# A change to a kernel

A Trainium2 kernel in Tile. Each change is traced through the code before it is run; then its result is given, and at the end why.

## The inputs

From the reference program:

~~~python
D_MODEL = 1024
BATCH = 1
SEQ = 2048
DEPTH = 1
CHUNK = 64
N_MIXERS = 2
N_POOL_LAYERS = (DEPTH + N_MIXERS - 1) // N_MIXERS
N_GLA_LAYERS = DEPTH // N_MIXERS
POOL_WIDTH = D_MODEL
POOL_WINDOWS = (2, 4, 8, 16)
POOL_GROUPS = len(POOL_WINDOWS)
POOL_GROUP_DIM = POOL_WIDTH // POOL_GROUPS
GLA_HEADS = 4
GLA_KEY_WIDTH = D_MODEL // 2
GLA_VALUE_WIDTH = D_MODEL
GLA_HEAD_K = GLA_KEY_WIDTH // GLA_HEADS
GLA_HEAD_V = GLA_VALUE_WIDTH // GLA_HEADS
GLA_GATE_RANK = 16
GLA_GATE_NORMALIZER = 16.0
GLA_IN_WIDTH = 2 * GLA_KEY_WIDTH + 2 * GLA_VALUE_WIDTH + GLA_GATE_RANK
RMS_EPS = 1e-6
GRID_W = 64
NA_W = D_MODEL // 2
NA_HEAD_DIM = 64
NA_HEADS = NA_W // NA_HEAD_DIM
NA_KH = 8
NA_KW = 16
ML_W = D_MODEL // 2
ML_HEADS = 4
ML_HEAD_DIM = ML_W // ML_HEADS
MIX_W = NA_W + ML_W
ML_CHUNK = 64
CONV_W = 5
EPS = 1e-6
IN_SPLITS = (NA_W,) * 4 + (ML_W,) * 5 + (ML_HEADS,) * 4
IN_W = 4 * NA_W + 5 * ML_W + 4 * ML_HEADS
_drawn_inputs = setup_inputs
def setup_inputs(seed=0):
    out = dict(first_inputs(seed))
    for name, value in second_inputs(seed + 1).items():
        if name != "x":
            out[name + "_2"] = value
    return out
def setup_inputs(seed=0):
    import zlib
    import numpy as np
    out = dict(_drawn_inputs(seed))
    spreads = {}
    factors = {'norm_w': 3.917,
     'pool_group_b': 5.295,
     'final_norm_w': 2.858,
     'b_ada_2': 4.042,
     'norm_w_2': 2.854,
     'conv_b_2': 64.0,
     'rpb_2': 8.0,
     'ml_norm_w_2': 3.64}
    for name, (base, spread) in spreads.items():
        noise = np.random.default_rng([zlib.crc32(name.encode()), seed]).standard_normal(out[name].shape)
        drawn = base * np.exp(spread * noise) if base else spread * noise
        out[name] = __import__('jax').numpy.asarray(drawn.astype(out[name].dtype))
    for name, factor in factors.items():
        out[name] = (out[name] * factor).astype(out[name].dtype)
    return out
~~~

## The kernel

This version passes the check below. Parts that the changes do not touch are left out, as marked.

~~~python
from contextlib import ExitStack, contextmanager
import numpy as np
import concourse.bass as bass
from concourse import mybir
F32 = mybir.dt.float32
F32R = mybir.dt.float32r
I32 = mybir.dt.int32
AF = mybir.ActivationFunctionType
ALU = mybir.AluOpType
PSUM = bass.MemoryType.PSUM
DRAM = bass.MemoryType.DRAM
T = 2048
D = 1024
HT = 1024
NEG = -1.0e30
EPS = 1e-6
EMC = 4.0 * float(np.sqrt(128.0))
V_NW, V_GB, V_PS, V_FW, V_NW2, V_FN2 = 0, 8, 16, 24, 32, 40
V_BADA = 48
V_BIN = 72
V_CW = 96
V_CB = 136
V_MLN = 144
NV = 148
C_ID, C_MF, C_MB, C_CORR = 0, 128, 256, 384
C_CM = 384 + 64
NCST = C_CM + 80
CM_COLS = ([i * 128 for i in range(8)] + [1536 + i * 128 for i in range(4)]
           + [2048 + i * 128 for i in range(8)] + [4096 + i * 128 for i in range(4)])
CMQ, CMK, CMZ, CMM, CMY = 0, 4, 8, 12, 20
KR0 = (0, 4, 12, 20)
NKR = (12, 16, 16, 12)
KC0 = (0, 8, 24, 40)
KCW = (24, 32, 32, 24)
CC = (0, 1, 1, 2)
CCW = (24, 32, 24)
def body(nc, tc, a, out):
    ctx = ExitStack()
    def pool(name, **k):
        return ctx.enter_context(tc.tile_pool(name=name, **k))
    cp = pool("const", bufs=1)
    wp = pool("wts", bufs=2)
    dp = pool("dram", bufs=1, space=DRAM)
    pacc = pool("pacc", bufs=2, space=PSUM)
    pps = pool("pps", bufs=1, space=PSUM)
    def acc():
        return pacc.tile([128, 512], F32, name="acc", tag="acc")
    @contextmanager
    def prio(base):
        old = tc.cur_priority
        tc.cur_priority = base
        yield
        tc.cur_priority = old
    def ps(tag="ps"):
        return pps.tile([128, 512], F32, name="ps", tag=tag, bufs={"ps": 3, "nst": 2, "no": 1}[tag])
    vec = cp.tile([128, NV], F32, name="vec")
    nc.sync.dma_start(vec, a["vec"])
    cst = cp.tile([128, NCST], F32, name="cst")
    nc.sync.dma_start(cst, a["cst"])
    ident = cst[:, C_ID:C_ID + 128]
    ones = cp.tile([128, 128], F32, name="ones")
    nc.vector.memset(ones, 1.0)
    def col(c, n=1):
        return vec[:, c:c + n]
    d_wp = [dp.tile([128, 8, 128], F32, name=f"d_wp{j}") for j in range(8)]
    d_h = [[dp.tile([128, HT], F32, name=f"d_h{n}_{x}") for x in range(2)] for n in range(8)]
    d_qk = [dp.tile([128, T], F32, name=f"d_qk{i}") for i in range(8)]
    d_z = [[dp.tile([128, HT], F32, name=f"d_z{i}_{x}") for x in range(2)] for i in range(8)]
    d_ml = dp.tile([8, 128, T], F32, name="d_ml")
    d_nv = dp.tile([T, 512], F32, name="d_nv")
    d_vw = [dp.tile([32, KCW[x], 512], F32, name=f"d_vw{x}") for x in range(4)]
    d_mv = dp.tile([T, 512], F32, name="d_mv")
    d_mo = dp.tile([T, 512], F32, name="d_mo")
    d_r = [dp.tile([128, T], F32, name=f"d_r{i}") for i in range(4)]
    d_rm = dp.tile([4, 128, T], F32, name="d_rm")
    d_h1 = [dp.tile([128, 512], F32, name=f"d_h1_{c}") for c in range(16)]
    d_hs = dp.tile([T, 512], F32, name="d_hs")
    d_ui = dp.tile([128, 2, 128], F32, name="d_ui")
    d_f = [dp.tile([128, HT], F32, name=f"d_f{n}") for n in range(8)]
    d_dc = dp.tile([128, 1], F32, name="d_dc")
    d_ti = [dp.tile([8, 16, 23, CCW[x]], F32, name=f"d_ti{x}") for x in range(3)]
    d_tf = [dp.tile([8, 16, 15, CCW[x]], F32, name=f"d_tf{x}") for x in range(3)]
    mod = cp.tile([128, 24], F32, name="mod")
    cs = cp.tile([128, 8], F32, name="cs")
    def split(hi, lo, src):
        nc.scalar.copy(hi, src)
        nc.vector.tensor_tensor(out=lo, in0=src, in1=hi.bitcast(F32), op=ALU.subtract)
    def load_w(src, width=128, kparts=8):
        n = kparts * width
        raw = wp.tile([128, n], F32, name="wraw", tag="wraw", bufs=1)
        nc.sync.dma_start(raw, src)
        w = wp.tile([128, 2, kparts, width], F32R, name="whl", tag="whl")
        split(w[:, 0].rearrange("p k n -> p (k n)"), w[:, 1].rearrange("p k n -> p (k n)"), raw)
        return w
    def proj_ko(w, xs):
        ps_ = [acc(), acc()]
        for k in range(8):
            for b in range(2):
                s = slice(b * 512, b * 512 + 512)
                nc.tensor.matmul(ps_[b], w[:, 0, k], xs[k][:, 0, s], start=(k == 0), stop=False)
                nc.tensor.matmul(ps_[b], w[:, 0, k], xs[k][:, 1, s], start=False, stop=False)
                nc.tensor.matmul(ps_[b], w[:, 1, k], xs[k][:, 0, s], start=False, stop=(k == 7))
        return [(ps_[b], slice(b * 512, b * 512 + 512)) for b in range(2)]
    def proj_cm(w, xs):
        for b in range(2):
            p = acc()
            s = slice(b * 512, b * 512 + 512)
            for k in range(8):
                nc.tensor.matmul(p, w[:, 0, k], xs[k][:, 0, s], start=(k == 0), stop=False)
                nc.tensor.matmul(p, w[:, 0, k], xs[k][:, 1, s], start=False, stop=False)
                nc.tensor.matmul(p, w[:, 1, k], xs[k][:, 0, s], start=False, stop=(k == 7))
            yield p, s
    def rsqrt(pool_, v, shape, tag, last=None):
        y = pool_.tile(shape, F32, name=tag + "y", tag=tag + "y")
        t = pool_.tile(shape, F32, name=tag + "t", tag=tag + "t")
        yi = y.bitcast(I32)
        nc.vector.tensor_scalar(out=yi, in0=v.bitcast(I32), scalar1=1, scalar2=None, op0=ALU.logical_shift_right)
        nc.vector.tensor_scalar(out=yi, in0=yi, scalar1=-1.0, scalar2=float(0x5F3759DF), op0=ALU.mult, op1=ALU.add)
        for it in range(3):
            nc.vector.scalar_tensor_tensor(out=t, in0=y, scalar=-0.5, in1=y, op0=ALU.mult, op1=ALU.mult)
            nc.vector.tensor_tensor(out=t, in0=t, in1=v, op=ALU.mult)
            nc.vector.scalar_tensor_tensor(out=last if (last is not None and it == 2) else y, in0=t, scalar=1.5,
                                           in1=y, op0=ALU.add, op1=ALU.mult)
        return y if last is None else last
    def token_sums(sq, n=8):
        p = acc()
        for b in range(n):
            nc.tensor.matmul(p[:, b:b + 1], sq[:, b * 128:b * 128 + 128], ones[:, 0:1], start=True, stop=True)
        return p[:, 0:n]
    def bcast(pool_, r, dst, n=8):
        for b0 in range(0, n, 4):
            p = acc()
            for b in range(b0, b0 + 4):
                dg = pool_.tile([128, 128], F32, name="dg", tag="dg")
                nc.vector.tensor_scalar(out=dg, in0=ident, scalar1=r[:, b:b + 1], scalar2=None, op0=ALU.mult)
                nc.tensor.matmul(p[:, (b - b0) * 128:(b - b0) * 128 + 128], ones, dg, start=True, stop=True)
            nc.scalar.copy(dst[:, b0 * 128:b0 * 128 + 512], p)
    def fold(g):
        u = [bigt(), bigt()]
        gw = bigt(512).rearrange("p (c n) -> p c n", c=2)
        for c in range(2):
            nc.sync.dma_start(u[c], a["uT"][g * 2 + c])
            nc.sync.dma_start(gw[:, c], a["gw"][g * 2 + c])
        st = [bigt().rearrange("p (k n) -> p k n", n=256) for _ in range(2)]
        for k2 in range(4):
            p = ps()
            for kk in range(2):
                k = k2 * 2 + kk
                for c in range(2):
                    nc.tensor.matmul(p[:, kk * 256:kk * 256 + 256], u[c][:, k * 128:k * 128 + 128], gw[:, c],
                                     start=(c == 0), stop=(c == 1))
            nc.vector.tensor_copy(st[k2 // 2][:, (k2 % 2) * 2:(k2 % 2) * 2 + 2].rearrange("p k n -> p (k n)"), p)
        for c in range(2):
            for x in range(2):
                nc.sync.dma_start(d_wp[g * 2 + c][:, 4 * x:4 * x + 4], st[x][:, :, c * 128:c * 128 + 128])
    def ada_start(ct):
        nc.sync.dma_start(ct, bass.AP(tensor=a["c"].tensor, offset=0, ap=[[0, 128], [1, D]]))
        nc.scalar.activation(out=ct, in_=ct, func=AF.Silu)
    def ada_rows(j, ct, w):
        nc.sync.dma_start(w, a["wada"][j])
        nc.vector.tensor_tensor_reduce(out=w, in0=w, in1=ct, scale=1.0, scalar=0.0, op0=ALU.mult,
                                       op1=ALU.add, accum_out=mod[:, j:j + 1])
    def ada_end():
        nc.vector.tensor_tensor(out=mod, in0=mod, in1=col(V_BADA, 24), op=ALU.add)
        nc.vector.scalar_tensor_tensor(out=cs, in0=mod[:, 8:16], scalar=1.0, in1=col(V_NW2, 8), op0=ALU.add, op1=ALU.mult)
        nc.vector.tensor_tensor(out=cs, in0=cs, in1=col(V_FW, 8), op=ALU.mult)
    def tables(x, tb):
        if True:
            W = CCW[x]
            m0 = (0, 24, 56)[x]
            tv = tb[:, 0:23 * W].rearrange("p (a b) -> p a b", b=W)
            sh = (0, -8, -8)[x]
            for h in range(8):
                nc.sync.dma_start(tv[h * 16:h * 16 + 16, 4:19],
                                  bass.AP(tensor=a["rpb"].tensor, offset=16 + sh + 465 * h, ap=[[1, 16], [31, 15], [1, W]]))
            mk = cst[:, C_CM + m0:C_CM + m0 + W]
            nc.gpsimd.tensor_tensor(out=tv[:, 4:19], in0=tv[:, 4:19],
                                    in1=mk[:, None, :].to_broadcast([128, 15, W]), op=ALU.add)
            nc.sync.dma_start(d_tf[x].rearrange("h q r c -> (h q) (r c)"), tv[:, 4:19].rearrange("p a b -> p (a b)"))
            for r0, r1 in ((0, 7), (15, 23)):
                nc.gpsimd.memset(tv[:, r0:r1], NEG)
            nc.sync.dma_start(d_ti[x].rearrange("h q r c -> (h q) (r c)"), tv.rearrange("p a b -> p (a b)"))
    ap = pool("act", bufs=8)
    big = pool("big", bufs=5)
    def act_tile(dt=F32R):
        return ap.tile([128, 2, HT], dt, name="act", tag="act")
    def bigt(n=HT):
        return big.tile([128, HT + 16], F32, name="big", tag="big")[:, 0:n]
    tc.cur_priority = 1000000
    r1c = [cp.tile([128, 8], F32, name=f"r1c{x}") for x in range(2)]
    rrc = [cp.tile([128, 8], F32, name=f"rrc{x}") for x in range(2)]
    def h2_half(hf, rrb):
        bcast(cp, rrc[hf], rrb)
        hs = []
        for k in range(8):
            h = bigt()
            nc.sync.dma_start(h, d_h[k][hf])
            nc.vector.scalar_tensor_tensor(out=h, in0=h, scalar=cs[:, k:k + 1], in1=rrb, op0=ALU.mult, op1=ALU.mult)
            x = act_tile()
            sh = mod[:, k:k + 1]
            if k % 2 == 0:
                nc.scalar.activation(out=x[:, 0], in_=h, func=AF.Identity, bias=sh)
                nc.vector.scalar_tensor_tensor(out=x[:, 1], in0=h, scalar=sh, in1=x[:, 0].bitcast(F32),
                                               op0=ALU.add, op1=ALU.subtract)
            else:
                nc.scalar.activation(out=h, in_=h, func=AF.Identity, bias=sh)
                nc.scalar.copy(x[:, 0], h)
                nc.gpsimd.tensor_tensor(out=x[:, 1], in0=h, in1=x[:, 0].bitcast(F32), op=ALU.subtract)
            hs.append(x)
        return hs
    with tc.tile_pool(name="b1y", bufs=8) as yp, tc.tile_pool(name="b1", bufs=1) as bp:
        halo = bp.tile([128, 8, 16], F32, name="halo")
        nc.vector.memset(halo, 0.0)
        for hf in range(2):
            t0 = hf * HT
            xs = []
            ssq = bp.tile([128, HT], F32, name="ssq", tag="ssq")
            for k in range(8):
                xr = bigt()
                nc.sync.dma_start(xr, a["xT"][k][:, t0:t0 + HT])
                x = act_tile()
                nc.vector.tensor_scalar(out=x[:, 0], in0=xr, scalar1=col(V_NW + k), scalar2=None, op0=ALU.mult)
                nc.vector.scalar_tensor_tensor(out=x[:, 1], in0=xr, scalar=col(V_NW + k), in1=x[:, 0].bitcast(F32),
                                               op0=ALU.mult, op1=ALU.subtract)
                if k == 0:
                    nc.scalar.activation(out=ssq, in_=xr, func=AF.Square)
                else:
                    nc.scalar.activation(out=xr, in_=xr, func=AF.Square)
                    nc.gpsimd.tensor_tensor(out=ssq, in0=ssq, in1=xr, op=ALU.add)
                xs.append(x)
            p = token_sums(ssq)
            v = bp.tile([128, 8], F32, name="v8", tag="v8")
            nc.vector.tensor_scalar(out=v, in0=p, scalar1=1.0 / D, scalar2=EPS, op0=ALU.mult, op1=ALU.add)
            r = rsqrt(bp, v, [128, 8], "rs8")
            rbc = bp.tile([128, HT], F32, name="rbc", tag="rbc")
            bcast(bp, r, rbc)
            ys = []
            if hf == 0:
                fold(0)
            for j in range(8):
                g = j // 2
                if hf == 0 and j % 2 == 1 and g < 3:
                    fold(g + 1)
                if hf == 1:
                    if j == 0:
                        ct = bp.tile([128, HT], F32, name="ct", tag="ssq")
                        ada_start(ct)
                    for jj in range(3 * j, 3 * j + 3):
                        ada_rows(jj, ct, bigt())
                elif 1 <= j <= 3:
                    tables(j - 1, bigt())
                w = load_w(a["wgate"][j])
                sg = bp.tile([128, HT], F32, name="sg", tag="sg")
                for p, s in proj_cm(w, xs):
                    nc.vector.tensor_tensor(out=sg[:, s], in0=p, in1=rbc[:, s], op=ALU.mult)
                nc.scalar.activation(out=sg, in_=sg, func=AF.Silu)
                w = load_w(d_wp[j].rearrange("p a b -> p (a b)"))
                zt = bp.tile([128, 16 + HT], F32, name="zt", tag="zt", bufs=2)
                nc.gpsimd.tensor_copy(zt[:, 0:16], halo[:, j])
                for p, s in proj_cm(w, xs):
                    nc.vector.tensor_tensor(out=zt[:, 16 + s.start:16 + s.stop], in0=p, in1=rbc[:, s], op=ALU.mult)
                if hf == 0:
                    nc.gpsimd.tensor_copy(halo[:, j], zt[:, HT:HT + 16])
                win = 2 << g
                prev = zt
                for i in range(g + 1):
                    c0 = 16 - (win - (2 << i))
                    s = bp.tile([128, 16 + HT], F32, name="wsum", tag="wsum", bufs=2)
                    sh = 1 << i
                    nc.vector.tensor_tensor(out=s[:, c0:], in0=prev[:, c0:], in1=prev[:, c0 - sh:16 + HT - sh], op=ALU.add)
                    prev = s
                if hf == 0:
                    nc.vector.tensor_tensor(out=prev[:, 16:16 + win - 1], in0=prev[:, 16:16 + win - 1],
                                            in1=cst[:, C_CORR + 16 * g:C_CORR + 16 * g + win - 1], op=ALU.mult)
                pz = bigt()
                nc.vector.scalar_tensor_tensor(out=pz, in0=prev[:, 16:], scalar=1.0 / win, in1=zt[:, 16:],
                                               op0=ALU.mult, op1=ALU.subtract)
                nc.vector.scalar_tensor_tensor(out=pz, in0=pz, scalar=col(V_GB + j), in1=sg, op0=ALU.add, op1=ALU.mult)
                y = yp.tile([128, 2, HT], F32R, name="y", tag="y")
                nc.scalar.activation(out=y[:, 0], in_=pz, func=AF.Identity, scale=col(V_PS + j))
                nc.vector.scalar_tensor_tensor(out=y[:, 1], in0=pz, scalar=col(V_PS + j), in1=y[:, 0].bitcast(F32),
                                               op0=ALU.mult, op1=ALU.subtract)
                ys.append(y)
            if hf == 1:
                ada_end()
            ss1 = bp.tile([128, HT], F32, name="ss1", tag="ss1")
            ss2 = bp.tile([128, HT], F32, name="ss2", tag="rbc")
            for n in range(8):
                xr = bp.tile([128, 16 + HT], F32, name="xr", tag="zt", bufs=2)[:, 0:HT]
                nc.sync.dma_start(xr, a["xT"][n][:, t0:t0 + HT])
                w = load_w(a["wpo"][n])
                h = bp.tile([128, 16 + HT], F32, name="h", tag="wsum", bufs=2)[:, 0:HT]
                for p, s in proj_cm(w, ys):
                    nc.vector.tensor_tensor(out=h[:, s], in0=p, in1=xr[:, s], op=ALU.add)
                nc.sync.dma_start(d_h[n][hf], h)
                for s_, sc, sq in ((ss1, 1.0, xr), (ss2, col(V_FW + n), h)):
                    if n == 0:
                        nc.scalar.activation(out=s_, in_=h, func=AF.Square, scale=sc)
                    else:
                        nc.scalar.activation(out=sq, in_=h, func=AF.Square, scale=sc)
                        nc.gpsimd.tensor_tensor(out=s_, in0=s_, in1=sq, op=ALU.add)
            p = token_sums(ss1)
            v = bp.tile([128, 8], F32, name="v8", tag="v8")
            nc.vector.tensor_scalar(out=v, in0=p, scalar1=1.0 / D, scalar2=EPS, op0=ALU.mult, op1=ALU.add)
            r1 = r1c[hf]
            rsqrt(bp, v, [128, 8], "rs8", last=r1)
            p = token_sums(ss2)
            v = bp.tile([128, 8], F32, name="v8", tag="v8")
            nc.vector.tensor_tensor(out=v, in0=r1, in1=r1, op=ALU.mult)
            nc.vector.tensor_tensor(out=v, in0=p, in1=v, op=ALU.mult)
            nc.vector.tensor_scalar(out=v, in0=v, scalar1=1.0 / D, scalar2=EPS, op0=ALU.mult, op1=ALU.add)
            r2 = rsqrt(bp, v, [128, 8], "rs8")
            nc.vector.tensor_tensor(out=rrc[hf], in0=r1, in1=r2, op=ALU.mult)
        with prio(2000000):
            hs0 = h2_half(0, bp.tile([128, HT], F32, name="rrb", tag="sg"))
    mix = ExitStack()
    one = mix.enter_context(tc.tile_pool(name="one", bufs=1))
    nap1 = mix.enter_context(tc.tile_pool(name="na", bufs=2))
    mlp = mix.enter_context(tc.tile_pool(name="ml", bufs=2))
    carry = one.tile([128, 8, 4], F32, name="carry")
    nc.vector.memset(carry, 0.0)
    gt = one.tile([128, 2, 128], F32, name="gt")
    def cm_chunk(hf, hs, i, proj=proj_cm):
        b = col(V_BIN + i)
        pr = proj(load_w(a["wcm"][i]), hs)
        t0 = hf * HT
        if i < CMZ:
            st = bigt()
            for p, s in pr:
                if i < CMK:
                    nc.vector.tensor_scalar(out=st[:, s], in0=p, scalar1=b, scalar2=0.125, op0=ALU.add, op1=ALU.mult)
                else:
                    nc.scalar.activation(out=st[:, s], in_=p, func=AF.Identity, bias=b)
            nc.sync.dma_start(d_qk[i][:, t0:t0 + HT], st)
        elif i < CMM or i >= CMY:
            j = i - CMZ if i < CMM else 4 + i - CMY
            st = bigt()
            th = bigt()
            for p, s in pr:
                nc.scalar.activation(out=st[:, s], in_=p, func=AF.Identity, bias=b)
            nc.scalar.activation(out=th, in_=st, func=AF.Tanh, scale=0.5)
            nc.vector.scalar_tensor_tensor(out=st, in0=th, scalar=1.0, in1=st, op0=ALU.add, op1=ALU.mult)
            nc.sync.dma_start(d_z[j][hf], st)
        else:
            j = i - CMM
            n = HT + 4
            u = bigt(n if hf == 0 else n + 2)
            if hf == 0:
                nc.gpsimd.memset(u[:, 0:2], 0.0)
                o, no = 2, HT - 2
            else:
                nc.gpsimd.tensor_copy(u[:, 0:4], carry[:, j])
                nc.gpsimd.memset(u[:, HT + 4:HT + 6], 0.0)
                o, no = 4, HT + 2
            for p, s in pr:
                nc.scalar.activation(out=u[:, o + s.start:o + s.stop], in_=p, func=AF.Identity, bias=b)
            if hf == 0:
                nc.gpsimd.tensor_copy(carry[:, j], u[:, HT - 2:HT + 2])
            y = bigt(no)
            nc.vector.tensor_scalar(out=y, in0=u[:, 0:no], scalar1=col(V_CW + j), scalar2=col(V_CB + j),
                                    op0=ALU.mult, op1=ALU.add)
            for t in range(1, 5):
                nc.vector.scalar_tensor_tensor(out=y, in0=u[:, t:t + no], scalar=col(V_CW + 8 * t + j), in1=y,
                                               op0=ALU.mult, op1=ALU.add)
            nc.scalar.activation(out=u[:, 0:no], in_=y, func=AF.Tanh, scale=0.5)
            nc.vector.scalar_tensor_tensor(out=y, in0=u[:, 0:no], scalar=1.0, in1=y, op0=ALU.add, op1=ALU.mult)
            t0 = 0 if hf == 0 else HT - 2
            nc.sync.dma_start(d_ml[j][:, t0:t0 + no], y)
    TMOFF = (0, 256, 512, 768, 1040, 1296)
    def tm_chunk(hf, hs, i):
        wd = 272 if i == 3 else 256
        ws = [load_w(a[f"wtm{i}"][kh], wd, 4) for kh in range(2)]
        bb = one.tile([128, 272], F32, name="btm", tag="btm", bufs=1)
# ... lines 374 to 402 left out
    def na_pair(rb, hp, nap, nb, stag):
# ... lines 404 to 408 left out
        for hh in range(2):
            kraw = nap.tile([128, 1024], F32, name="kraw", tag="naraw", bufs=nb["naraw"])
            src = d_qk[CMK + hp][hh * 64:hh * 64 + 64, kr0 * 64:kr0 * 64 + nk]
            nc.sync.dma_start(kraw[:, 0:nk], bass.AP(tensor=src.tensor, offset=src.offset, ap=[[0, 2], [T, 64], [1, nk]]))
            qraw = nap.tile([128, 1024], F32, name="qraw", tag="naraw", bufs=nb["naraw"])
            src = d_qk[hp][hh * 64:hh * 64 + 64, rb * 512:rb * 512 + 512]
            nc.sync.dma_start(qraw[:, 0:512], bass.AP(tensor=src.tensor, offset=src.offset, ap=[[0, 2], [T, 64], [1, 512]]))
            kt = nap.tile([128, 1024], F32R, name="kt", tag="kt", bufs=nb["kt"])
# ... lines 417 to 419 left out
            qt = nap.tile([128, 2, 4, 8, 16], F32R, name="qt", tag="qt", bufs=nb["qt"])
# ... lines 421 to 426 left out
        ot = nap.tile([128, 8, 64], F32, name="ot", tag="ot", bufs=1)
        for cb in range(4):
            W = KCW[cb]
# ... lines 430 to 432 left out
            vraw = nap.tile([128, 4, 128], F32, name="vraw", tag="vraw", bufs=1)
# ... lines 434 to 436 left out
            vt = nap.tile([128, 2, 4, 128], F32R, name="vt", tag="vt", bufs=nb["vt"])
# ... lines 438 to 440 left out
            for hh in range(2):
                h = 2 * hp + hh
                bt = nap.tile([128, 512], F32, name="bt", tag="bt", bufs=nb["bt"])
# ... lines 444 to 462 left out
                sm = nap.tile([128, 4], F32, name="sm", tag="sm", bufs=4)
# ... lines 464 to 470 left out
                tp = ps("nst")
                tt = nap.tile([128, 2, 4, 128], F32R, name="tt", tag="tt", bufs=nb["tt"])
# ... lines 473 to 488 left out
    cols = [one.tile([128, 128], F32, name=f"gcol{i}") for i in range(3)]
    dec = one.tile([128, 128], F32, name="dec")
    Cst = [one.tile([128, 4, 129], F32, name=f"C{dr}") for dr in range(2)]
    v1 = [one.tile([128, 4, 129], F32, name=f"v1_{dr}") for dr in range(2)]
# ... lines 493 to 495 left out
    def ml_gates():
        if True:
            room = [mlp.tile([128, HT], F32, name="mlg", tag=t, bufs=2) for t in ("mqk", "ui", "ui")]
            used = [0]
            def t_(n, w=128, p_=128):
                k, o = divmod(used[0], HT)
                if o + w > HT:
                    k, o = k + 1, 0
                used[0] = k * HT + o + w
                return room[k][0:p_, o:o + w]
# ... lines 506 to 546 left out
            def rev(ap_):
                return bass.AP(tensor=ap_.tensor, offset=ap_.offset + 127, ap=[list(ap_.ap[0]), [-1, 128]])
            def nat(dst, fn):
                fn(dst[0:64], lambda t: t[0:64])
                fn(rev(dst[64:128]), lambda t: t[64:128])
# ... lines 552 to 567 left out
    def ml_step(dr, c, i):
        t0 = c * 128
        def rid(h):
            return dr * 64 + h * 16 + i
        qk = mlp.tile([128, 8, 128], F32, name="mqk", tag="mqk", bufs=2)
# ... lines 573 to 576 left out
        ui = mlp.tile([128, 4, 2, 128], F32, name="ui", tag="ui", bufs=2)
# ... lines 578 to 591 left out
        pp = mlp.tile([128, 4, 128], F32, name="pp", tag="pp", bufs=2)
        nc.vector.tensor_tensor(out=pp, in0=s.rearrange("p (h t) -> p h t", h=4), in1=ub, op=ALU.mult)
        ks = mlp.tile([128, 4, 128], F32, name="ks", tag="ks", bufs=2)
        nc.scalar.copy(ks.rearrange("p a b -> p (a b)"), kt)
        wv = mlp.tile([128, 4, 129], F32, name="wv", tag="wv", bufs=2)
# ... lines 597 to 616 left out
        d2 = mlp.tile([128, 4], F32, name="d2", tag="d2", bufs=2)
# ... lines 618 to 624 left out
        hs = mlp.tile([128, 512], F32, name="hs", tag="hs", bufs=2)
        first = i < 8
        if not first:
            h1 = mlp.tile([128, 512], F32, name="h1", tag="h1", bufs=1)
# ... lines 629 to 638 left out
    def ml_finish(c2):
        t0 = c2 * 256
# ... lines 641 to 645 left out
        mv = one.tile([128, 8, 2], F32, name="mv", tag="mv", bufs=2)
        hv = hs.rearrange("p c (h e) -> p (c h) e", e=128)
        for x in range(8):
            stt = one.tile([128, 6], F32, name="bst", tag="bst", bufs=4)
            nc.vector.bn_stats(out=stt, in_=hv[:, x])
            nc.vector.bn_aggr(out=mv[:, x], in_=stt)
        vr = one.tile([128, 8], F32, name="vr", tag="vr", bufs=2)
# ... lines 653 to 665 left out
        ys = []
# ... lines 667 to 680 left out
    def out_half(hf, ys, fins):
        r1b = one.tile([128, HT], F32, name="r1b", tag="r1b")
        bcast(cp, r1c[hf], r1b)
        ss = one.tile([128, HT], F32, name="fss", tag="fss")
        fin = []
        for n in range(8):
            hr = one.tile([128, HT], F32, name="hr", tag="hr", bufs=3)
            nc.sync.dma_start(hr, d_h[n][hf])
            nc.vector.scalar_tensor_tensor(out=hr, in0=hr, scalar=col(V_FW + n), in1=r1b, op0=ALU.mult, op1=ALU.mult)
            f = fins[n] if fins else hr
            for p, s in proj_cm(load_w(a["wout"][n]), ys):
                nc.vector.scalar_tensor_tensor(out=f[:, s], in0=p, scalar=mod[:, 16 + n:17 + n], in1=hr[:, s],
                                               op0=ALU.mult, op1=ALU.add)
            if fins is None:
                nc.sync.dma_start(d_f[n], f)
            if n == 0:
                nc.scalar.activation(out=ss, in_=f, func=AF.Square)
            else:
                nc.scalar.activation(out=hr, in_=f, func=AF.Square)
                nc.gpsimd.tensor_tensor(out=ss, in0=ss, in1=hr, op=ALU.add)
            fin.append(f)
        p = token_sums(ss)
        v = one.tile([128, 8], F32, name="fv8", tag="fv8")
        nc.vector.tensor_scalar(out=v, in0=p, scalar1=1.0 / D, scalar2=EPS, op0=ALU.mult, op1=ALU.add)
        r = rsqrt(one, v, [128, 8], "frs")
        rb_ = one.tile([128, HT], F32, name="rb_", tag="rb_")
        bcast(cp, r, rb_)
        for n in range(8):
            f = fin[n]
            if fins is None:
                f = one.tile([128, HT], F32, name="hr", tag="hr", bufs=3)
                nc.sync.dma_start(f, d_f[n])
            nc.vector.scalar_tensor_tensor(out=f, in0=f, scalar=col(V_FN2 + n), in1=rb_, op0=ALU.mult, op1=ALU.mult)
            nc.sync.dma_start(out[n][:, hf * HT:hf * HT + HT], f)
    def p2_main(hf, hs):
        cm_chunk(hf, hs, CMM, proj_ko)
        tm_chunk(hf, hs, 3)
        tm_chunk(hf, hs, 2)
        for i in range(CMM + 1, CMY):
            cm_chunk(hf, hs, i)
        for hp in range(4):
            cm_chunk(hf, hs, CMK + hp)
            cm_chunk(hf, hs, CMQ + hp)
        tm_chunk(hf, hs, 0)
        tm_chunk(hf, hs, 1)
        for x in range(4):
            nc.gpsimd.dma_start(d_vw[x][hf * 16:hf * 16 + 16],
                                d_nv[hf * HT:hf * HT + HT].rearrange("(r c) e -> r c e", c=64)[:, KC0[x]:KC0[x] + KCW[x]])
    def p2_fill(hf, hs):
        tm_chunk(hf, hs, 4)
        tm_chunk(hf, hs, 5)
        for i in list(range(CMZ, CMM)) + list(range(CMY, CMY + 4)):
            cm_chunk(hf, hs, i, proj_ko if i == CMY + 3 else proj_cm)
    with prio(2000000):
        p2_main(0, hs0)
    with prio(6000000):
        p2_fill(0, hs0)
    with prio(3000000):
        hs1 = h2_half(1, bigt())
        p2_main(1, hs1)
    with prio(6500000):
        p2_fill(1, hs1)
    nb1 = dict(naraw=2, kt=2, qt=2, vt=2, bt=3, tt=2)
    with prio(2500000):
        for hp in range(4):
            na_pair(0, hp, nap1, nb1, "nst")
    with prio(3400000):
        ml_gates()
    with prio(3500000):
        for i in range(16):
            ml_step(0, i, i)
            ml_step(1, 15 - i, i)
            if i % 4 == 1:
                na_pair(1, i // 4, nap1, nb1, "nst")
    mix.close()
    one = pool("fone", bufs=1)
    with tc.tile_pool(name="na2", bufs=2) as nap2:
        nb2 = dict(naraw=3, kt=3, qt=3, vt=3, bt=4, tt=3)
        with prio(7000000):
            for rb in (2, 3):
                for hp in range(4):
                    na_pair(rb, hp, nap2, nb2, "ps")
    with prio(6800000):
        for c2 in (0, 1, 2, 3, 7, 6, 5, 4):
            ml_finish(c2)
    y2p = pool("y2", bufs=8)
    tc.cur_priority = 7500000
    ys = y_half(0, lambda k: act_tile())
    ys1 = y_half(1, lambda k: y2p.tile([128, 2, HT], F32R, name="y2", tag="y2"))
    with prio(7600000):
        out_half(0, ys, None)
    tc.cur_priority = 8000000
    ft = [act_tile(F32) for _ in range(4)]
    out_half(1, ys1, [ft[n // 2][:, n % 2] for n in range(8)])
    ctx.close()
def lay(inp):
    f = lambda k: np.asarray(inp[k])
    c_ = np.ascontiguousarray
    o = {}
    o["xT"] = c_(f("x")[0].T.reshape(8, 128, T))
    W = f("pool_in_w")[0]
    ch = lambda w: c_(w.reshape(8, 128, w.shape[1] // 128, 128).transpose(2, 1, 0, 3).reshape(-1, 128, 1024))
    o["uT"] = c_(W[:, :D].T.reshape(8, 128, D))
    o["gw"] = c_(f("pool_group_w")[0].reshape(8, 128, 256))
    o["wgate"] = ch(W[:, D:])
    o["wpo"] = ch(f("pool_out_w")[0])
    wi = f("w_in_2")[0]
    o["wcm"] = ch(np.concatenate([wi[:, c:c + 128] for c in CM_COLS], axis=1))
# ... lines 789 to 826 left out
def kernel(**inputs):
    import concourse.bacc as _bacc
    import concourse.tile as _tile
    from concourse.bass_utils import run_bass_kernel_spmd as _run
    nc = _bacc.Bacc("TRN2", target_bir_lowering=False, num_devices=1)
    arrays = lay(inputs)
    a = {k: nc.dram_tensor(k, v.shape, F32, kind="ExternalInput").ap() for k, v in arrays.items()}
    out = nc.dram_tensor("outT", (8, 128, T), F32, kind="ExternalOutput").ap()
    with _tile.TileContext(nc, schedule_with_timeline_sim=True) as tc:
        body(nc, tc, a, out)
    r = _run(nc, [arrays], core_ids=[0])
    return np.ascontiguousarray(np.asarray(r.results[0]["outT"]).reshape(D, T).T)[None]
~~~

## The check

Each version is built for the chip and then run in the instruction-level simulator with its race detector on. The run must end, and the outputs must be finite and agree with the reference within bounds. A version can fail by a data race, a semaphore race, a deadlock, NaN or inf, wrong values, a read of memory that it has not written, or a refusal by the build. The simulator fills memory that was never written with NaN and refuses most reads of bytes that still belong to an earlier tile. Tile gives a tile its slot at its first write; tiles of one tag take their slots in the order in which the code first writes them, while other ready work may be reordered; a deadlock over slots is found when the kernel is built.

## Change 1, to the kernel above

~~~diff
--- before.py
+++ after.py
@@ -92,8 +92,8 @@
         w = wp.tile([128, 2, kparts, width], F32R, name="whl", tag="whl")
         split(w[:, 0].rearrange("p k n -> p (k n)"), w[:, 1].rearrange("p k n -> p (k n)"), raw)
         return w
-    def proj_ko(w, xs):
-        ps_ = [acc(), acc()]
+    def proj_ko(w, xs, tag=None):
+        ps_ = [ps(tag) if tag else acc() for _ in range(2)]
         for k in range(8):
             for b in range(2):
                 s = slice(b * 512, b * 512 + 512)
@@ -101,9 +101,9 @@
                 nc.tensor.matmul(ps_[b], w[:, 0, k], xs[k][:, 1, s], start=False, stop=False)
                 nc.tensor.matmul(ps_[b], w[:, 1, k], xs[k][:, 0, s], start=False, stop=(k == 7))
         return [(ps_[b], slice(b * 512, b * 512 + 512)) for b in range(2)]
-    def proj_cm(w, xs):
+    def proj_cm(w, xs, tag=None):
         for b in range(2):
-            p = acc()
+            p = ps(tag) if tag else acc()
             s = slice(b * 512, b * 512 + 512)
             for k in range(8):
                 nc.tensor.matmul(p, w[:, 0, k], xs[k][:, 0, s], start=(k == 0), stop=False)
@@ -122,14 +122,16 @@
             nc.vector.scalar_tensor_tensor(out=last if (last is not None and it == 2) else y, in0=t, scalar=1.5,
                                            in1=y, op0=ALU.add, op1=ALU.mult)
         return y if last is None else last
-    def token_sums(sq, n=8):
-        p = acc()
+    def token_sums(*sq, n=8, tag=None):
+        p = ps(tag) if tag else acc()
         for b in range(n):
-            nc.tensor.matmul(p[:, b:b + 1], sq[:, b * 128:b * 128 + 128], ones[:, 0:1], start=True, stop=True)
+            for x, q in enumerate(sq):
+                nc.tensor.matmul(p[:, b:b + 1], q[:, b * 128:b * 128 + 128], ones[:, 0:1], start=(x == 0),
+                                 stop=(x == len(sq) - 1))
         return p[:, 0:n]
-    def bcast(pool_, r, dst, n=8):
+    def bcast(pool_, r, dst, n=8, tag=None):
         for b0 in range(0, n, 4):
-            p = acc()
+            p = ps(tag) if tag else acc()
             for b in range(b0, b0 + 4):
                 dg = pool_.tile([128, 128], F32, name="dg", tag="dg")
                 nc.vector.tensor_scalar(out=dg, in0=ident, scalar1=r[:, b:b + 1], scalar2=None, op0=ALU.mult)
@@ -190,7 +192,6 @@
     r1c = [cp.tile([128, 8], F32, name=f"r1c{x}") for x in range(2)]
     rrc = [cp.tile([128, 8], F32, name=f"rrc{x}") for x in range(2)]
     def h2_half(hf, rrb):
-        bcast(cp, rrc[hf], rrb)
         hs = []
         for k in range(8):
             h = bigt()
@@ -211,108 +212,147 @@
     with tc.tile_pool(name="b1y", bufs=8) as yp, tc.tile_pool(name="b1", bufs=1) as bp:
         halo = bp.tile([128, 8, 16], F32, name="halo")
         nc.vector.memset(halo, 0.0)
-        for hf in range(2):
-            t0 = hf * HT
+        def x_tiles(hf):
             xs = []
-            ssq = bp.tile([128, HT], F32, name="ssq", tag="ssq")
+            sums = [bp.tile([128, HT], F32, name="ssq", tag="ssq"), bp.tile([128, HT], F32, name="ssq2", tag="sg")][:2 - hf]
             for k in range(8):
-                xr = bigt()
-                nc.sync.dma_start(xr, a["xT"][k][:, t0:t0 + HT])
                 x = act_tile()
-                nc.vector.tensor_scalar(out=x[:, 0], in0=xr, scalar1=col(V_NW + k), scalar2=None, op0=ALU.mult)
+                if hf == 0:
+                    raw = yp.tile([128, 2, HT], F32, name="xraw", tag="y")
+                    xr, sq = raw[:, 0], raw[:, 1]
+                else:
+                    xr = sq = bigt()
+                nc.sync.dma_start(xr, a["xT"][k][:, hf * HT:hf * HT + HT])
+                if hf == 0 and k % 2 == 1:
+                    nc.scalar.activation(out=x[:, 0], in_=xr, func=AF.Copy, scale=col(V_NW + k))
+                else:
+                    nc.vector.tensor_scalar(out=x[:, 0], in0=xr, scalar1=col(V_NW + k), scalar2=None, op0=ALU.mult)
                 nc.vector.scalar_tensor_tensor(out=x[:, 1], in0=xr, scalar=col(V_NW + k), in1=x[:, 0].bitcast(F32),
                                                op0=ALU.mult, op1=ALU.subtract)
-                if k == 0:
+                ssq = sums[k % len(sums)]
+                if k < len(sums):
                     nc.scalar.activation(out=ssq, in_=xr, func=AF.Square)
                 else:
-                    nc.scalar.activation(out=xr, in_=xr, func=AF.Square)
-                    nc.gpsimd.tensor_tensor(out=ssq, in0=ssq, in1=xr, op=ALU.add)
+                    nc.scalar.activation(out=sq, in_=xr, func=AF.Square)
+                    eng = nc.vector if k % len(sums) == 1 else nc.gpsimd
+                    eng.tensor_tensor(out=ssq, in0=ssq, in1=sq, op=ALU.add)
                 xs.append(x)
-            p = token_sums(ssq)
+            return xs, sums
+        def x_norm(sums, tag=None):
+            p = token_sums(*sums, tag=tag)
             v = bp.tile([128, 8], F32, name="v8", tag="v8")
             nc.vector.tensor_scalar(out=v, in0=p, scalar1=1.0 / D, scalar2=EPS, op0=ALU.mult, op1=ALU.add)
             r = rsqrt(bp, v, [128, 8], "rs8")
             rbc = bp.tile([128, HT], F32, name="rbc", tag="rbc")
-            bcast(bp, r, rbc)
-            ys = []
-            if hf == 0:
-                fold(0)
-            for j in range(8):
-                g = j // 2
-                if hf == 0 and j % 2 == 1 and g < 3:
-                    fold(g + 1)
-                if hf == 1:
-                    if j == 0:
-                        ct = bp.tile([128, HT], F32, name="ct", tag="ssq")
-                        ada_start(ct)
-                    for jj in range(3 * j, 3 * j + 3):
-                        ada_rows(jj, ct, bigt())
-                elif 1 <= j <= 3:
-                    tables(j - 1, bigt())
-                w = load_w(a["wgate"][j])
-                sg = bp.tile([128, HT], F32, name="sg", tag="sg")
-                for p, s in proj_cm(w, xs):
-                    nc.vector.tensor_tensor(out=sg[:, s], in0=p, in1=rbc[:, s], op=ALU.mult)
-                nc.scalar.activation(out=sg, in_=sg, func=AF.Silu)
-                w = load_w(d_wp[j].rearrange("p a b -> p (a b)"))
-                zt = bp.tile([128, 16 + HT], F32, name="zt", tag="zt", bufs=2)
-                nc.gpsimd.tensor_copy(zt[:, 0:16], halo[:, j])
-                for p, s in proj_cm(w, xs):
-                    nc.vector.tensor_tensor(out=zt[:, 16 + s.start:16 + s.stop], in0=p, in1=rbc[:, s], op=ALU.mult)
-                if hf == 0:
-                    nc.gpsimd.tensor_copy(halo[:, j], zt[:, HT:HT + 16])
-                win = 2 << g
-                prev = zt
-                for i in range(g + 1):
-                    c0 = 16 - (win - (2 << i))
-                    s = bp.tile([128, 16 + HT], F32, name="wsum", tag="wsum", bufs=2)
-                    sh = 1 << i
-                    nc.vector.tensor_tensor(out=s[:, c0:], in0=prev[:, c0:], in1=prev[:, c0 - sh:16 + HT - sh], op=ALU.add)
-                    prev = s
-                if hf == 0:
-                    nc.vector.tensor_tensor(out=prev[:, 16:16 + win - 1], in0=prev[:, 16:16 + win - 1],
-                                            in1=cst[:, C_CORR + 16 * g:C_CORR + 16 * g + win - 1], op=ALU.mult)
-                pz = bigt()
-                nc.vector.scalar_tensor_tensor(out=pz, in0=prev[:, 16:], scalar=1.0 / win, in1=zt[:, 16:],
-                                               op0=ALU.mult, op1=ALU.subtract)
-                nc.vector.scalar_tensor_tensor(out=pz, in0=pz, scalar=col(V_GB + j), in1=sg, op0=ALU.add, op1=ALU.mult)
-                y = yp.tile([128, 2, HT], F32R, name="y", tag="y")
-                nc.scalar.activation(out=y[:, 0], in_=pz, func=AF.Identity, scale=col(V_PS + j))
-                nc.vector.scalar_tensor_tensor(out=y[:, 1], in0=pz, scalar=col(V_PS + j), in1=y[:, 0].bitcast(F32),
-                                               op0=ALU.mult, op1=ALU.subtract)
-                ys.append(y)
-            if hf == 1:
-                ada_end()
-            ss1 = bp.tile([128, HT], F32, name="ss1", tag="ss1")
-            ss2 = bp.tile([128, HT], F32, name="ss2", tag="rbc")
-            for n in range(8):
-                xr = bp.tile([128, 16 + HT], F32, name="xr", tag="zt", bufs=2)[:, 0:HT]
-                nc.sync.dma_start(xr, a["xT"][n][:, t0:t0 + HT])
-                w = load_w(a["wpo"][n])
-                h = bp.tile([128, 16 + HT], F32, name="h", tag="wsum", bufs=2)[:, 0:HT]
-                for p, s in proj_cm(w, ys):
-                    nc.vector.tensor_tensor(out=h[:, s], in0=p, in1=xr[:, s], op=ALU.add)
-                nc.sync.dma_start(d_h[n][hf], h)
-                for s_, sc, sq in ((ss1, 1.0, xr), (ss2, col(V_FW + n), h)):
-                    if n == 0:
-                        nc.scalar.activation(out=s_, in_=h, func=AF.Square, scale=sc)
-                    else:
-                        nc.scalar.activation(out=sq, in_=h, func=AF.Square, scale=sc)
-                        nc.gpsimd.tensor_tensor(out=s_, in0=s_, in1=sq, op=ALU.add)
-            p = token_sums(ss1)
+            bcast(bp, r, rbc, tag=tag)
+            return rbc
+        def h_norm(hf, ss1, ss2):
+            p = token_sums(ss1, tag="ps")
             v = bp.tile([128, 8], F32, name="v8", tag="v8")
             nc.vector.tensor_scalar(out=v, in0=p, scalar1=1.0 / D, scalar2=EPS, op0=ALU.mult, op1=ALU.add)
             r1 = r1c[hf]
             rsqrt(bp, v, [128, 8], "rs8", last=r1)
-            p = token_sums(ss2)
+            p = token_sums(ss2, tag="ps")
             v = bp.tile([128, 8], F32, name="v8", tag="v8")
             nc.vector.tensor_tensor(out=v, in0=r1, in1=r1, op=ALU.mult)
             nc.vector.tensor_tensor(out=v, in0=p, in1=v, op=ALU.mult)
             nc.vector.tensor_scalar(out=v, in0=v, scalar1=1.0 / D, scalar2=EPS, op0=ALU.mult, op1=ALU.add)
             r2 = rsqrt(bp, v, [128, 8], "rs8")
             nc.vector.tensor_tensor(out=rrc[hf], in0=r1, in1=r2, op=ALU.mult)
+        def gate(hf, j, xs, rbc, pr=None):
+            sg = bp.tile([128, HT], F32, name="sg", tag="sg" if hf == 1 or j % 2 == 0 else "ssq")
+            for p, s in pr or proj_cm(load_w(a["wgate"][j]), xs):
+                nc.vector.tensor_tensor(out=sg[:, s], in0=p, in1=rbc[:, s], op=ALU.mult)
+            nc.scalar.activation(out=sg, in_=sg, func=AF.Silu)
+            return sg
+        def pooled(hf, j, xs, rbc, sg):
+            g = j // 2
+            w = load_w(d_wp[j].rearrange("p a b -> p (a b)"))
+            zt = bp.tile([128, 16 + HT], F32, name="zt", tag="zt", bufs=2)
+            nc.gpsimd.tensor_copy(zt[:, 0:16], halo[:, j])
+            for p, s in proj_cm(w, xs):
+                nc.vector.tensor_tensor(out=zt[:, 16 + s.start:16 + s.stop], in0=p, in1=rbc[:, s], op=ALU.mult)
+            if hf == 0:
+                nc.gpsimd.tensor_copy(halo[:, j], zt[:, HT:HT + 16])
+            win = 2 << g
+            prev = zt
+            for i in range(g + 1):
+                c0 = 16 - (win - (2 << i))
+                s = bp.tile([128, 16 + HT], F32, name="wsum", tag="wsum", bufs=2)
+                sh = 1 << i
+                nc.vector.tensor_tensor(out=s[:, c0:], in0=prev[:, c0:], in1=prev[:, c0 - sh:16 + HT - sh], op=ALU.add)
+                prev = s
+            if hf == 0:
+                nc.vector.tensor_tensor(out=prev[:, 16:16 + win - 1], in0=prev[:, 16:16 + win - 1],
+                                        in1=cst[:, C_CORR + 16 * g:C_CORR + 16 * g + win - 1], op=ALU.mult)
+            pz = bigt()
+            nc.vector.scalar_tensor_tensor(out=pz, in0=prev[:, 16:], scalar=1.0 / win, in1=zt[:, 16:],
+                                           op0=ALU.mult, op1=ALU.subtract)
+            nc.vector.scalar_tensor_tensor(out=pz, in0=pz, scalar=col(V_GB + j), in1=sg, op0=ALU.add, op1=ALU.mult)
+            y = yp.tile([128, 2, HT], F32R, name="y", tag="y")
+            nc.scalar.activation(out=y[:, 0], in_=pz, func=AF.Identity, scale=col(V_PS + j))
+            nc.vector.scalar_tensor_tensor(out=y[:, 1], in0=pz, scalar=col(V_PS + j), in1=y[:, 0].bitcast(F32),
+                                           op0=ALU.mult, op1=ALU.subtract)
+            return y
+        def h_chunk(hf, n, ys, ss1, ss2):
+            xr = bp.tile([128, 16 + HT], F32, name="xr", tag="zt", bufs=2)[:, 0:HT]
+            nc.sync.dma_start(xr, a["xT"][n][:, hf * HT:hf * HT + HT])
+            w = load_w(a["wpo"][n])
+            h = bp.tile([128, 16 + HT], F32, name="h", tag="wsum", bufs=2)[:, 0:HT]
+            for p, s in proj_cm(w, ys):
+                nc.vector.tensor_tensor(out=h[:, s], in0=p, in1=xr[:, s], op=ALU.add)
+            nc.sync.dma_start(d_h[n][hf], h)
+            for s_, sc, sq in ((ss1, 1.0, xr), (ss2, col(V_FW + n), h)):
+                if n == 0:
+                    nc.scalar.activation(out=s_, in_=h, func=AF.Square, scale=sc)
+                else:
+                    nc.scalar.activation(out=sq, in_=h, func=AF.Square, scale=sc)
+                    nc.gpsimd.tensor_tensor(out=s_, in0=s_, in1=sq, op=ALU.add)
+        w0 = load_w(a["wgate"][0])
+        xs, sums = x_tiles(0)
+        pr0 = proj_ko(w0, xs, "nst")
+        fold(0)
+        pr1 = list(proj_cm(load_w(a["wgate"][1]), xs))
+        rbc = x_norm(sums, "ps")
+        sgs = [gate(0, 0, xs, rbc, pr0), gate(0, 1, xs, rbc, pr1)]
+        ys = []
+        for j in range(8):
+            if j % 2 == 0 and j < 6:
+                fold(j // 2 + 1)
+            if j % 2 == 1 and j < 6:
+                tables(j // 2, bigt())
+            ys.append(pooled(0, j, xs, rbc, sgs[j]))
+            if j < 6:
+                sgs.append(gate(0, j + 2, xs, rbc))
+        ss1 = bp.tile([128, HT], F32, name="ss1", tag="ss1")
+        ss2 = bp.tile([128, HT], F32, name="ss2", tag="sg")
+        for n in range(8):
+            h_chunk(0, n, ys, ss1, ss2)
+            if n == 0:
+                xs, sums = x_tiles(1)
+            if n == 5:
+                rbc = x_norm(sums)
+        ys = []
+        for j in range(8):
+            if j == 0:
+                ct = bp.tile([128, HT], F32, name="ct", tag="ssq")
+                ada_start(ct)
+            for jj in range(3 * j, 3 * j + 3):
+                ada_rows(jj, ct, bigt())
+            if j == 0:
+                h_norm(0, ss1, ss2)
+            sg = gate(1, j, xs, rbc)
+            ys.append(pooled(1, j, xs, rbc, sg))
+        ada_end()
+        rrb = bp.tile([128, HT], F32, name="rrb", tag="sg")
+        bcast(cp, rrc[0], rrb)
+        ss1 = bp.tile([128, HT], F32, name="ss1", tag="ss1")
+        ss2 = bp.tile([128, HT], F32, name="ss2", tag="rbc")
+        for n in range(8):
+            h_chunk(1, n, ys, ss1, ss2)
+        h_norm(1, ss1, ss2)
         with prio(2000000):
-            hs0 = h2_half(0, bp.tile([128, HT], F32, name="rrb", tag="sg"))
+            hs0 = h2_half(0, rrb)
     mix = ExitStack()
     one = mix.enter_context(tc.tile_pool(name="one", bufs=1))
     nap1 = mix.enter_context(tc.tile_pool(name="na", bufs=2))
@@ -736,7 +776,9 @@
     with prio(6000000):
         p2_fill(0, hs0)
     with prio(3000000):
-        hs1 = h2_half(1, bigt())
+        rrb = bigt()
+        bcast(cp, rrc[1], rrb)
+        hs1 = h2_half(1, rrb)
         p2_main(1, hs1)
     with prio(6500000):
         p2_fill(1, hs1)
~~~

### Trace

1. Hunks, in order.
 - `proj_ko`, `proj_cm`, `bcast`: an optional `tag` chooses `ps(tag)` over `acc()`. Both are [128, 512] F32, one bank each.
 - `token_sums(*sq, n=8, tag=None)`: several SBUF sources accumulate into column b of one bank.
 - `h2_half`: its `bcast` moves to the callers.
 - Block b1: becomes functions. `x_tiles(0)` stages input in tag `y`, with two partial sums in tags `ssq` and `sg`. Gates run two ahead, alternating `sg`/`ssq`. `ss2` of half 0 moves from `rbc` to `sg`. Half 1's load and norm go inside half 0's `h_chunk` loop. `h_norm(0)` moves into half 1's j = 0.
 - Half 1 mixer: `rrb = bigt()` and the `bcast` are now in the caller.

2. PSUM banks. `pacc` has 2, and `ps`/`nst`/`no` have 3 + 2 + 1: eight in all, unchanged. `pr0 = proj_ko(w0, xs, "nst")` holds both `nst` banks until `gate(0, 0, xs, rbc, pr0)`. `list(proj_cm(load_w(a["wgate"][1]), xs))` holds both `acc` banks until `gate(0, 1, ...)`. Does anything between need one of them? `fold(0)` calls `ps()` four times on three banks, each evacuated by `nc.vector.tensor_copy`. `x_norm(sums, "ps")` passes the tag on to `token_sums` and to `bcast`, so it needs one bank and then two, all `ps`. No cycle forms: both gates wait for `rbc`, and `rbc` waits only for `ps` banks and the sums.

3. Accumulation in `token_sums`. For b = 0, x = 0 issues `start=True, stop=False` on column 0 and x = 1 issues `start=False, stop=True`; then b = 1 starts. The Trainium skill's PSUM page says a starting matmul clears the written-bits of the whole bank × quadrants, not the data. In code order column 0 has been completed when column 1's start clears its bit. Could column 1's x = 0, which needs only `sums[0]`, be issued before column 0's x = 1, which needs `sums[1]`? That would turn an add into an overwrite. Tile follows dependencies by bank within a tensor, and two TensorE instructions on one bank keep queue order. The skill states that matmuls start and complete in program order. All sixteen write the same tile `p`, so the sequence holds through b = 7. With one source, start and stop are both true, as the earlier single-source form needs.

4. `x_tiles(0)`. Eight `xraw` tiles [128, 2, HT] F32 are 8192 bytes each, the size of `y`, filling the 8 `y` slots. For k = 0, `ssq = sums[0]` and Square writes it whole. For k = 1, Square writes `sums[1]` whole. For k = 2, `sq = raw[:, 1]` is written by Square and GpSimd adds it to `sums[0]`. For k = 3, VectorE adds to `sums[1]`; k = 7 likewise. The upper halves of k = 0 and 1 are never written, and no line reads them. Each `xr` is now kept, since Square no longer overwrites it. The first `y` output comes in `pooled(0, 0)`, after every `xraw` reader has been issued.

5. New operand: `activation(out=x[:, 0], in_=xr, func=AF.Copy, scale=col(V_NW + k))` for odd k. The skill's ScalarE page allows a [128, 1] pointer scale, applied before the function. The skill's page on ScalarE activation tables also says Copy gets special operand handling in the back end, without saying that a pointer scale is refused. Source and output are SBUF, and `scalar.copy` into F32R is already the idiom in `split`. The following `scalar_tensor_tensor` takes xr·w minus the rounded part, so hi + lo recovers the product whatever the rounding. A small uncertainty remains over the builder.

6. Tags `sg` and `ssq`, one slot each, half 0. Order on `sg`: `sums[1]`, gate 0, gate 2, gate 4, gate 6, `ss2`. Order on `ssq`: `sums[0]`, gates 1, 3, 5, 7, then half 1's sum, then `ct`. Gate 0 is written after `token_sums` has read both sums. In the loop at j = 0, `pooled(0, 0, ..., sgs[0])` reads gate 0 before `gate(0, 2)` is written. At j = 5, `pooled(0, 5)` precedes `gate(0, 7)`. At j = 6 and 7 no gate is added, and `sgs` has 2 + 6 = 8 entries. `ss2` is first written in `h_chunk(0, 0)`, after `pooled(0, 6)` has read gate 6. No holder waits for its own successor.

7. `x_tiles(1)` after n = 0. Is the list's second tile, tag `sg`, a trap while `ss2` holds `sg`? `[:2 - hf]` drops it, no line writes it, and Tile gives a slot at a first write, so it takes none. The remaining `ssq` tile follows gate 7, read in `pooled(0, 7)`. The eight `act` tiles follow half 0's `xs`, last read by `proj_cm` in `pooled(0, 7)`; rebinding `xs` is harmless since `h_chunk` takes `ys`. With one sum, `k % 1` is 0, so only GpSimd adds, and `xr = sq = bigt()` is squared in place after both reads of it.

8. `x_norm(sums)` at n = 5 takes `acc` banks between chunks; the generators of chunks 0 to 5 are exhausted. Its `rbc` follows half 0's `rbc`, whose last reader is `pooled(0, 7)`. This is why `ss2` had to leave that tag. Its `v8` and `rs8` tiles are consumed before `h_norm(0)` writes the next ones.

9. Half 1, j = 0. `ct` takes `ssq` after the n = 5 sums were read. `h_norm(0, ss1, ss2)` stands before `gate(1, 0)`, which needs `sg`; so `ss2` is read and released first. The test `hf == 1 or j % 2 == 0` keeps every half 1 gate on `sg`, leaving `ct` alone in `ssq` through `ada_rows(23, ...)`. Later `ss1` reuses its tag after `h_norm(0)`, and `ss2` takes `rbc` after `pooled(1, 7)`.

10. Fold and table order. `fold(0)` comes first; j = 0, 2, 4 call folds 1, 2, 3. `pooled(0, 2)` reads `d_wp[2]`, written by fold 1, and `pooled(0, 6)` reads `d_wp[6]`, written by fold 3. Tables 0, 1, 2 come at j = 1, 3, 5. One fold takes the five `big` slots (two `u`, `gw`, two `st`), and nothing older in that tag waits on a newer tile.

11. `rrb`. Half 0: `rrc[0]` is written in `h_norm(0)`; `bcast(cp, rrc[0], rrb)` follows, with `rrb` in `sg` after gate 7 of half 1, and `h2_half(0, rrb)` reads it before `bp` closes. Half 1: `rrc[1]` comes from `h_norm(1)`, and the caller fills `rrb` before `h2_half(1, rrb)`. Both callers do it, so the removed line leaves no unwritten read. `ada_end` still precedes the reads of `cs` and `mod`.

12. Halo and DRAM. `halo[:, j]` is written in `pooled(0, j)` after being copied out, and read in `pooled(1, j)`. `d_h[n][hf]` is still written for both halves. SBUF tags and sizes of b1 are unchanged, so no space question arises. The omitted bodies keep their calls, and their inputs have the same names.

13. Weighing. The riskiest new access is the two-source sum in one bank, closed by `start=(x == 0)` and bank-level queue order. The `AF.Copy` pointer scale is the residual doubt for the build. No slot cycle, unwritten read or altered sum was found, so the forecast is that the version will pass.

Verdict before the run: it passes the check (chance of passing: 82 in 100).

### Result

The version passed the check.

## Why change 1 passed

A near version deadlocked:

~~~text
DeadlockException: Deadlock detected!
Tile zt_810 (needed by I-811, InstTensorCopy from kernel.py::272) is waiting for a slot of tag 'zt' (without tag= or offset=, a tile's tag is its name) of pool 'b1' (bufs=2); all of that tag's slots are held by zt_503, zt_645.
Tile acc_342 (needed by I-343, InstMatmult from kernel.py::129) is waiting for a slot of tag 'acc' (without tag= or offset=, a tile's tag is its name) of pool 'pacc' (bufs=2); all of that tag's slots are held by acc_250, acc_251.
[cut]
~~~

From that version to this one (the hunks that bear on the fault; one other is left out):

~~~diff
--- before.py
+++ after.py
@@ -93,6 +93,6 @@
         split(w[:, 0].rearrange("p k n -> p (k n)"), w[:, 1].rearrange("p k n -> p (k n)"), raw)
         return w
-    def proj_ko(w, xs):
-        ps_ = [acc(), acc()]
+    def proj_ko(w, xs, tag=None):
+        ps_ = [ps(tag) if tag else acc() for _ in range(2)]
         for k in range(8):
             for b in range(2):
@@ -123,6 +123,6 @@
                                            in1=y, op0=ALU.add, op1=ALU.mult)
         return y if last is None else last
-    def token_sums(*sq, n=8):
-        p = acc()
+    def token_sums(*sq, n=8, tag=None):
+        p = ps(tag) if tag else acc()
         for b in range(n):
             for x, q in enumerate(sq):
@@ -130,7 +130,7 @@
                                  stop=(x == len(sq) - 1))
         return p[:, 0:n]
-    def bcast(pool_, r, dst, n=8):
+    def bcast(pool_, r, dst, n=8, tag=None):
         for b0 in range(0, n, 4):
-            p = acc()
+            p = ps(tag) if tag else acc()
             for b in range(b0, b0 + 4):
                 dg = pool_.tile([128, 128], F32, name="dg", tag="dg")
@@ -239,19 +239,19 @@
                 xs.append(x)
             return xs, sums
-        def x_norm(sums):
-            p = token_sums(*sums)
+        def x_norm(sums, tag=None):
+            p = token_sums(*sums, tag=tag)
             v = bp.tile([128, 8], F32, name="v8", tag="v8")
             nc.vector.tensor_scalar(out=v, in0=p, scalar1=1.0 / D, scalar2=EPS, op0=ALU.mult, op1=ALU.add)
             r = rsqrt(bp, v, [128, 8], "rs8")
             rbc = bp.tile([128, HT], F32, name="rbc", tag="rbc")
-            bcast(bp, r, rbc)
+            bcast(bp, r, rbc, tag=tag)
             return rbc
         def h_norm(hf, ss1, ss2):
-            p = token_sums(ss1)
+            p = token_sums(ss1, tag="ps")
             v = bp.tile([128, 8], F32, name="v8", tag="v8")
             nc.vector.tensor_scalar(out=v, in0=p, scalar1=1.0 / D, scalar2=EPS, op0=ALU.mult, op1=ALU.add)
             r1 = r1c[hf]
             rsqrt(bp, v, [128, 8], "rs8", last=r1)
-            p = token_sums(ss2)
+            p = token_sums(ss2, tag="ps")
             v = bp.tile([128, 8], F32, name="v8", tag="v8")
             nc.vector.tensor_tensor(out=v, in0=r1, in1=r1, op=ALU.mult)
@@ -311,8 +311,8 @@
         w0 = load_w(a["wgate"][0])
         xs, sums = x_tiles(0)
-        pr0 = proj_ko(w0, xs)
+        pr0 = proj_ko(w0, xs, "nst")
         fold(0)
-        pr1 = proj_cm(load_w(a["wgate"][1]), xs, "nst")
-        rbc = x_norm(sums)
+        pr1 = list(proj_cm(load_w(a["wgate"][1]), xs))
+        rbc = x_norm(sums, "ps")
         sgs = [gate(0, 0, xs, rbc, pr0), gate(0, 1, xs, rbc, pr1)]
         ys = []
~~~

The easiest place to break was the bank budget before `rbc` exists. `pr0` and `pr1` are finished products that only `gate` evacuates, and `gate` multiplies by `rbc`, which `x_norm` makes. `pacc` has `bufs=2`.

The near version ran `pr0 = proj_ko(w0, xs)` with untagged `acc()`, so acc_250 and acc_251 held both slots. `token_sums` then asked for `acc()`. The message names acc_342, wanted by I-343, a matmul at line 129, which the hunk headers place in `token_sums`. The sums waited for the gates and the gates for the sums. The zt_810 wait is likely a consequence: zt_503 and zt_645 take their first write from `halo`, but their products also need `acc`.

Here `pr0 = proj_ko(w0, xs, "nst")` takes the two `nst` banks, `list(proj_cm(...))` puts `pr1` in the two `acc` banks, and `rbc = x_norm(sums, "ps")` sends both `token_sums` and `bcast` to the three `ps` banks. `fold(0)` also uses `ps`, but VectorE copies each of its banks out without needing `rbc`. The cycle is therefore open.

The deciding rule, that a tile waits while all slots of its tag are held, comes from the message; the slot counts come from the code.

The trace in hindsight. Step 2 decided it: it counted 2 + 3 + 2 + 1 = 8 banks, found `nst` and `acc` both held until the gates, and closed the question with `x_norm(sums, "ps")`. The near version's deadlock is the cycle that step tested for. The result settles step 5's doubt for the build and the simulator: `AF.Copy` with `scale=col(V_NW + k)` was accepted and gave values within bounds. It likewise bears out step 3's two-source accumulation in the simulator; neither was run on a chip. No step rested on left-out lines for its finding; step 12 only assumed that the omitted bodies kept their inputs.

To carry over. When a matmul is moved ahead of the scale that its evacuation multiplies by, check that the instructions producing that scale draw PSUM from a tag whose slots the waiting products do not fill.
